# A change to a kernel

A Trainium2 kernel in raw Bass. Each change is traced through the code before it is run; then its result is given, and at the end why.

## The inputs

From the reference program:

~~~python
D_MODEL = 1024
BATCH = 1
SEQ = 512
DEPTH = 2
CHUNK = 64
QBLK = 128
POOL_WIDTH = D_MODEL
POOL_GROUPS = 4
POOL_GROUP = POOL_WIDTH // POOL_GROUPS
POOL_WINDOWS = (2, 4, 8, 16)
DIFF_QK_DIM = 128
DIFF_V_DIM = 2 * DIFF_QK_DIM
DIFF_HEADS = D_MODEL // DIFF_V_DIM
DIFF_QK_WIDTH = DIFF_HEADS * 2 * DIFF_QK_DIM
DIFF_V_WIDTH = DIFF_HEADS * DIFF_V_DIM
ROT_DIM = DIFF_QK_DIM // 4
ROPE_THETA = 500000.0
N_BRANCHES = 2
IN_WIDTH = POOL_WIDTH + 2 * DIFF_QK_WIDTH + DIFF_V_WIDTH + N_BRANCHES * D_MODEL
FFN_HIDDEN = -(-8 * D_MODEL // (3 * 256)) * 256
NORM_EPS = 1e-6
HEAD_DIM = 64
BRANCH_WIDTH = D_MODEL
N_BRANCH = 3
SSM_INNER = BRANCH_WIDTH
SSM_HEAD_DIM = 64
SSM_HEADS = SSM_INNER // SSM_HEAD_DIM
SSM_GROUPS = 4
SSM_HEADS_PER_GROUP = SSM_HEADS // SSM_GROUPS
SSM_STATE = 128
SSM_CONV_DIM = SSM_INNER + 2 * SSM_GROUPS * SSM_STATE
CONV_WIDTH = 4
SSD_CHUNK = 128
SWA_HEADS = BRANCH_WIDTH // HEAD_DIM
SWA_KV_HEADS = 4
SWA_GROUP = SWA_HEADS // SWA_KV_HEADS
def setup_inputs(seed=0):
    out = dict(first_inputs(seed))
    for name, value in second_inputs(seed + 1).items():
        if name != "x":
            out[name + "_2"] = value
    return out
def setup_inputs(seed=0):
    import zlib
    import numpy as np
    out = dict(_drawn_inputs(seed))
    spreads = {}
    factors = {'q_norm_g': 5.807,
     'k_norm_g': 5.933,
     'lam_k2': 4.165,
     'subln_g': 4.354,
     'pool_scale': 4.314,
     'norm2_g': 2.721,
     'conv_b_2': 41.787,
     'sinks_2': 64.0,
     'gate_bias_2': 15.19,
     'norm_w_2': 3.75,
     'd_skip_2': 64.0,
     'ssm_norm_w_2': 5.798,
     'f_bias_2': 64.0}
    for name, (base, spread) in spreads.items():
        noise = np.random.default_rng([zlib.crc32(name.encode()), seed]).standard_normal(out[name].shape)
        drawn = base * np.exp(spread * noise) if base else spread * noise
        out[name] = __import__('jax').numpy.asarray(drawn.astype(out[name].dtype))
    for name, factor in factors.items():
        out[name] = (out[name] * factor).astype(out[name].dtype)
    return out
~~~

## The kernel

This version passes the check below. Parts that the changes do not touch are left out, as marked.

~~~python
import math
from contextlib import ExitStack
import numpy as np
import concourse.bass as bass
from concourse import mybir
F32 = mybir.dt.float32
F32R = mybir.dt.float32r
I32 = mybir.dt.int32
ALU = mybir.AluOpType
ACT = mybir.ActivationFunctionType
AX = mybir.AxisListType
P = 128
D = 1024
S = 512
DEPTH = 2
KT = D // P
QB = S // P
# ... lines 18 to 37 left out
NEG = -1.0e30
# ... lines 39 to 75 left out
        self.engine, self.sem, self.apart, self.n, self.seen = engine, sem, apart, 0, 0
# ... lines 77 to 84 left out
    def done(self):
        self.engine.wait_ge(self.sem, self.n)
        self.seen = self.n
    def done_before(self, last):
        self.engine.wait_ge(self.sem, self.n - last)
def program(nc, weights, par1, par2, const, norm_gains, x_in, out, NWAVES=NWAVES):
    ctx = ExitStack()
    with ctx:
# ... lines 93 to 96 left out
        psum = ctx.enter_context(nc.psum_tensor("banks", [P, 8, S], F32))
        def bank(n, m=1):
# ... lines 99 to 110 left out
        causal = sb("causal", [P, P])
# ... lines 112 to 148 left out
        cols = sb("cols", [P, 2, QB, 16], F32, second)
        ends = sb("ends", [P, 3, QB, 16], F32, second)
        t3 = ExitStack()
        cbuf = sb("cbuf", [P, 4, 3 + S], F32, t3)
        xd2 = sb("xd2", [P, 3, 256], F32, t3)
        btok = sb("btok", [P, 3, P], F32, t3)
        cbs = sb("cbs", [P, S], F32, t3)
# ... lines 156 to 188 left out
        xdt = merged[:, 4:6, :].rearrange("p a n -> p (a n)").rearrange("p (c n) -> p c n", c=QB)
# ... lines 190 to 205 left out
        act_own, dve_own = sem("act_own"), sem("dve_own")
        s_proj = [sem(f"projected_{b}") for b in "abc"]
        sems = {}
        def s(name):
            if name not in sems:
                sems[name] = sem(name)
            return sems[name]
# ... lines 213 to 261 left out
        def _(pe):
# ... lines 263 to 266 left out
            def tile_product(dst, p, unit, hi, lo, ks, step=1, start=True, stop=True):
                for i, k in enumerate(ks):
                    w = slice((unit + i * step) * P, (unit + i * step + 1) * P)
                    last_k = i == len(ks) - 1
                    pe.matmul(dst, whi[p][:, w], hi[:, k, :], start=start and i == 0, stop=False)
                    pe.matmul(dst, whi[p][:, w], lo[:, k, :], start=False, stop=False)
                    mm = pe.matmul(dst, wlo[p][:, w], hi[:, k, :], start=False, stop=stop and last_k)
# ... lines 274 to 289 left out
            def filler(products):
                steps = [(dst, p, unit, k) for dst, p, unit in products for k in range(KT)]
                def fill(count):
                    for _ in range(count):
                        dst, p, unit, k = steps.pop(0)
                        mm = tile_product(dst, p, unit + k, xhi, xlo, [k], start=k == 0, stop=k == KT - 1)
                    return mm
                return fill
            def wave_s_blocks(p, blocks, between=None, ks=range(KT)):
                for b in blocks:
                    dst = psum[:, 2 + b // 2, (b % 2) * 256:(b % 2) * 256 + 256]
                    t = slice(b * P, (b + 1) * P)
                    for k in ks:
                        w = slice(k * 256, (k + 1) * 256)
                        pe.matmul(dst, xhi[:, k, t], whi[p][:, w], start=k == 0, stop=False)
                        pe.matmul(dst, xlo[:, k, t], whi[p][:, w], start=False, stop=False)
                        mm = pe.matmul(dst, xhi[:, k, t], wlo[p][:, w], start=False, stop=k == KT - 1)
# ... lines 307 to 309 left out
            def column_sums(dst, src, tiles):
                for b in range(QB):
                    for i, t in enumerate(tiles):
                        mm = pe.matmul(dst[:, b:b + 1], src[:, t, b * P:(b + 1) * P], ones[:, 0:1],
# ... lines 314 to 339 left out
            def output_waves(first, q, name, L, it, between=None, operand=(yhi, ylo)):
# ... lines 341 to 343 left out
                if between is not None:
# ... lines 345 to 352 left out
                    start_wave(first, q % 2)
# ... lines 354 to 358 left out
                    start_wave(first + 1, (q + 1) % 2)
# ... lines 360 to 362 left out
                for i in range(0 if between is None else 2, 4):
                    wave_t(first + i, (q + i) % 2, *operand, ready if i == 0 else None, last_first=i == 3)
# ... lines 365 to 367 left out
            with pe.Fori(0, DEPTH) as L:
# ... lines 369 to 395 left out
                def head(h, first):
# ... lines 397 to 399 left out
                    if not first:
                        outputs_read(it)
                    tile_product(bank(2), 1, 0, xhi, xlo, range(KT))
                    if not first:
                        tail(it - 1, 0)
                    tile_product(bank(3), 1, KT, xhi, xlo, range(KT)).then_inc(wave_done, 1)
                    if not first:
# ... lines 407 to 429 left out
                    def scores(u):
# ... lines 431 to 433 left out
                        dst = psum[:, 4 + u % 3, 0:(i + 1) * P]
                        pe.matmul(dst, qk[:, c, i * P:(i + 1) * P], qk[:, 2 + c, 0:(i + 1) * P], start=True, stop=True)\
# ... lines 436 to 443 left out
                    fill = filler([(bank(0), 0, 0), (bank(1), 0, KT)])
# ... lines 445 to 451 left out
                    fill(4)
# ... lines 453 to 455 left out
                    fill(4)
                    turn(2)
                    scores(7)
                    fill(5)
                    turn(3)
                    fill(2)
# ... lines 462 to 467 left out
                    fill(1).then_inc(wave_done, 1)
# ... lines 469 to 481 left out
                    start_wave(base + W_DOWN + i, p, banks=False)
                    for f in (4, 5, 0, 1, 2, 3, 6, 7) if stop else (4, 5, 6, 7, 2, 3, 0, 1):
                        if start and f == 2:
                            pe.wait_ge(drained[1], base + W_DOWN + 1)
                        if start and f == 0:
                            pe.wait_ge(drained[0], base + W_DOWN + 3)
                        for k2 in range(2):
                            w = slice((k2 * KT + f) * P, (k2 * KT + f + 1) * P)
                            pe.matmul(bank(f), whi[p][:, w], hhi[:, k0 + k2, :], start=start and k2 == 0, stop=False)
                            pe.matmul(bank(f), whi[p][:, w], hlo[:, k0 + k2, :], start=False, stop=False)
                            mm = pe.matmul(bank(f), wlo[p][:, w], hhi[:, k0 + k2, :], start=False,
                                           stop=stop and k2 == 1)
                        if stop and f in (5, 1, 3):
                            mm.then_inc(s("down_pair"), 1)
                    mm.then_inc(wave_done, 1)
                down(0, 1, 2, start=True)
                pe.wait_ge(s("hidden"), FT * (L + 1))
                apart(pe)
                with pe.Fori(0, 4) as j:
                    down(2 * j + 1, 0, 4 * j + 4)
                    down(2 * j + 2, 1, 4 * j + 6)
                down(9, 0, 20)
                down(10, 1, 0, stop=True)
            with pe.Fori(0, DEPTH) as L:
                base = L * N2 + DEPTH * N1
                raw_waves(L + 2 * DEPTH, base, 0, tiles(DOWN_ORDER),
                          {(0, 6): lambda: norm_sums(L + 2 * DEPTH, DOWN_ORDER), (1, 1): lambda: norm_spread(L + 2 * DEPTH)})
                def head_columns():
                    pe.wait_ge(s("head_rows"), L + 1)
                    pe.wait_ge(drained[0], base + W_SSM + 5)
                    apart(pe)
                    for a in range(2):
                        for c in range(QB):
                            src = (ya[0:16, 0, :] if a == 0 else cbs[0:16, :])[:, c * P:(c + 1) * P]
                            mm = pe.transpose(psum[:, 0, (a * QB + c) * 16:(a * QB + c + 1) * 16], src, ident[0:16, 0:16])
                    mm.then_inc(s("head_cols"), 1)
                def chunk_sums():
                    pe.wait_ge(s("cols_out"), L + 1)
                    pe.matmul(psum[:, 1, 0:64], cst[:, C_LAST:C_LAST + P], cols[:, 1, :, :].rearrange("p c h -> p (c h)"),
                              start=True, stop=True).then_inc(s("chunk_sums"), 1)
                def ssm_tail(it, step):
                    if step == 0:
                        pe.wait_ge(s("ya_added"), it + 1)
                        column_sums(psum[:, 4, 0:QB], dm, [0]).then_inc(s("ya_sums"), 1)
                    else:
                        pe.wait_ge(s("ya_diag"), it + 1)
                        pe.matmul(bank(5), ones, cbs[:, :], start=True, stop=True).then_inc(s("ya_spread"), 1)
                def ssm(g, first):
                    it = L * GROUPS + g
                    n = base + 4 * g + W_SSM
                    if not first:
                        start_wave(n, 1)
                        tile_product(bank(2), 1, 0, xhi, xlo, range(KT))
                        ssm_tail(it - 1, 0)
                        tile_product(bank(3), 1, KT, xhi, xlo, range(KT)).then_inc(wave_done, 1)
                        ssm_tail(it - 1, 1)
                    wave_t(n + 1, 0, xhi, xlo, normed(L + 2 * DEPTH) if first else None)
                    pe.wait_ge(s("ssm_ready"), it + 1)
                    start_wave(n + 2, 1)
                    tile_product(bank(2), 1, 0, xhi, xlo, range(KT))
                    fill = filler([(bank(3), 1, KT), (bank(0), 0, 0), (bank(1), 0, KT)])
                    fill(3)
                    if first:
                        head_columns()
                    fill(5).then_inc(wave_done, 1)
                    if first:
                        chunk_sums()
                    for t in range(3):
                        pe.wait_ge(s("conv"), 4 * it + t + 1)
                        for c in range(QB):
                            mm = pe.transpose(psum[:, 7 - t, c * P:(c + 1) * P], cv[:, t, c * P:(c + 1) * P], ident)
                        mm.then_inc(s("ssm_turned"), 1)
                    pe.wait_ge(s("conv"), 4 * it + 4)
                    for c in range(QB):
                        mm = pe.matmul(psum[:, 4, c * P:(c + 1) * P], cv[:, 2, c * P:(c + 1) * P], cv[:, 3, c * P:(c + 1) * P],
                                       start=True, stop=True)
                    mm.then_inc(s("ssm_turned"), 1)
                    start_wave(n + 3, 0)
                    fill(3)
                    pe.wait_ge(s("ssm_evac"), 2 * it + 2)
# ... lines 562 to 568 stand in the diff
                    mm.then_inc(s("states"), 1)
                    def rows(r):
                        if r == 0:
                            pe.wait_ge(s("decay_out"), it + 1)
                        if r >= 2:
                            pe.wait_ge(s("seg_read"), 16 * it + 4 * r - 4)
                        pe.matmul(bank(4 + r % 2), sel[:, r, :], cum[:, 0, :], start=True, stop=True).then_inc(s("seg"), 1)
# ... lines 576 to 581 stand in the diff
                        for c in range(QB):
                            for h in range(2):
                                r = 2 * t + h
                                mm = pe.matmul(psum[64 * h:64 * h + 64, 6, c * P:(c + 1) * P], xdt[:, c, r * 64:(r + 1) * 64],
                                               dm[:, h, c * P:(c + 1) * P], start=True, stop=True)
                        mm.then_inc(s("y_within"), 1)
                    def across(t):
                        for c in range(1, QB):
                            mm = pe.matmul(psum[:, 7, c * P:(c + 1) * P], hst[:, c - 1, t * P:(t + 1) * P],
                                           cv[:, 3, c * P:(c + 1) * P], start=True, stop=True)
                        mm.then_inc(s("y_across"), 1)
                    rows(0)
                    rows(1)
                    fill(6)
                    rows(2)
                    rows(3)
                    within(0)
                    across(0)
                    fill(6)
                    within(1)
                    across(1)
                    fill(1).then_inc(wave_done, 1)
                ssm(0, True)
                with pe.Fori(1, GROUPS) as g:
                    ssm(g, False)
                start_wave(base + W_Q, 1)
                tile_product(bank(2), 1, 0, xhi, xlo, range(KT))
                ssm_tail((L + 1) * GROUPS - 1, 0)
                tile_product(bank(3), 1, KT, xhi, xlo, range(KT)).then_inc(wave_done, 1)
                ssm_tail((L + 1) * GROUPS - 1, 1)
                def projection(first, b, between=None):
                    def ready(k):
                        if k == KT - 2:
                            pe.wait_ge(s("y_split"), (3 * L + b + 1) * GROUPS)
                    for i in range(4):
                        wave_t(first + i, i % 2, yhi, ylo, ready if i == 0 else None)
                        if i == 2 and between is not None:
                            between()
                swa = base + W_SWA
                def swa_turn_v(g):
                    pe.wait_ge(s("swa_kv"), L * GROUPS + g + 1)
                    for b in range(QB):
                        mm = pe.matmul(psum[:, 7, b * 64:(b + 1) * 64], swa_kv[64:128, b, :],
                                       cst[64:128, C_ID + 64:C_ID + 128], start=True, stop=True)
                    mm.then_inc(s("swa_v"), 1)
                def swa_fill(i):
                    w, kind, _, half = SWA_HALVES[i]
                    n, p, dst = swa + w, w % 2, bank(swa_bank(i))
                    if half == 0:
                        start_wave(n, p, banks=False)
                    if i < 2:
                        pe.wait_ge(drained[0], swa + 4)
                    elif i < 4:
                        pe.wait_ge(drained[1], swa + 4)
                    else:
                        q, count = swa_drained(i - 2)
                        pe.wait_ge(drained[q], swa + count)
                    mm = tile_product(dst, p, half * KT, xhi, xlo, range(KT))
                    mm.then_inc(wave_done if kind == "kv" or half else s("swa_half"), 1)
                def swa_scores(k):
                    g, m = divmod(k, SWA_PAIRS)
                    if m == 0:
                        pe.wait_ge(s("swa_roped"), 3 * (L * GROUPS + g) + 3)
                    if k:
                        pe.wait_ge(s("swa_probs"), 2 * SWA_STEPS * L + 2 * k)
                    r, hf = swa_unit(2 * k)
                    q = swa_q[g % 2]
                    for b in range(2):
                        blk = 2 * hf + b
                        k0 = max(blk - 1, 0) * P
                        for h in range(2):
                            o = 64 * h
                            mm = pe.matmul(psum[:, 4 + h, b * 256 + (0 if blk else P):(b + 1) * 256],
                                           q[o:o + 64, r // 2, blk * P:(blk + 1) * P], q[o:o + 64, 2, k0:(blk + 1) * P],
                                           start=True, stop=True)
                            if b:
                                mm.then_inc(s("swa_scores"), 1)
                def swa_turn(u):
                    pe.wait_ge(s("swa_weights"), 2 * SWA_STEPS * L + u + 1)
                    if u >= 2:
                        pe.wait_ge(s("swa_pt"), 2 * SWA_STEPS * L + u - 1)
                    for j in range(0 if swa_unit(u)[1] else 1, 4):
                        mm = pe.transpose(psum[:, 6 + u % 2, j * P:(j + 1) * P], pr2[:, u % 2, j * P:(j + 1) * P], ident)
                    mm.then_inc(s("swa_turned"), 1)
                def swa_output(k):
                    g, m = divmod(k, SWA_PAIRS)
                    r, hf = swa_unit(2 * k)
                    if m == 0:
                        pe.wait_ge(s("swa_read"), L * GROUPS + g + 1)
                        pe.wait_ge(s("swa_v_out"), L * GROUPS + g + 1)
                    pe.wait_ge(s("swa_pt"), 2 * SWA_STEPS * L + 2 * k + 2)
                    for b in range(2):
                        blk = 2 * hf + b
                        before = [a for a in range(2) if blk - 1 + a >= 0]
                        for a in before:
                            for h in range(2):
                                mm = pe.matmul(psum[64 * h:64 * h + 64, r // 2, blk * P:(blk + 1) * P],
# ... lines 679 to 783 left out
        def _(act):
            own = Steps(act, act_own, apart)
            def copy_hi(dst, src, name):
                act.activation(dst, src, ACT.Copy).then_inc(s(name), 1)
            def z_high(it, t):
                act.activation(xhi[:, t, :], x[:, t, :], ACT.Copy, scale=gains[:, bass.ds(KT * it + t, 1)])\
# ... lines 790 to 821 left out
            with act.Fori(0, DEPTH) as L:
# ... lines 823 to 844 left out
                with act.Fori(0, HEADS1) as h:
# ... lines 846 to 888 left out
                    copy_hi(yhi[:, bass.ds(2 * h, 2), :], merged[:, bass.ds(2 * h, 2), :], "merged_hi")
# ... lines 890 to 910 left out
            with act.Fori(0, DEPTH) as L:
# ... lines 912 to 942 left out
                def sums_hi():
                    act.wait_ge(s("head_rows"), L + 1)
                    apart(act)
                    for row in range(2):
                        r = slice(32 * row, 32 * row + 16)
                        act.activation(cum[r, row, :], cbs[r, :], ACT.Copy).then_inc(s("sums_hi"), 1)
                def end_decays():
                    act.wait_ge(s("chunk_sums"), L + 1)
                    act.wait_ge(s("end_gaps"), 2 * L + 1)
                    own(act.activation(ends[:, 0, :, :], ends[:, 0, :, :], ACT.Exp))
                    own(act.activation(ends[:, 1, :, :], psum[:, 1, 0:64].rearrange("p (c h) -> p c h", c=QB), ACT.Exp))
                    own.done()
                    act.nop().then_inc(s("end_decays"), 1)
                def gate(n, p, first_bank, dst, tile, name):
                    act.wait_ge(wave_done, n + 1)
                    own.begin()
                    for f in range(2):
                        own(act.activation(dst(f), bank(first_bank + f), ACT.Tanh, scale=0.5, bias=par[:, tile(f)]))
# ... lines 961 to 963 left out
                def ssm(g, first):
# ... lines 965 to 973 left out
                    if first:
# ... lines 975 to 987 left out
                    if first:
                        end_decays()
                    act.wait_ge(s("ssm_turned"), 4 * it + 3)
                    act.activation(btok[:, :, :], psum[:, 5, 0:3 * P].rearrange("p (c n) -> p c n", c=3), ACT.Copy)\
                       .then_inc(s("ssm_evac"), 1)
                    act.wait_ge(s("decay_rows"), it + 1)
                    act.activation(ea[:, :, :], bank(4, 2), ACT.Exp).then_inc(s("decay_out"), 1)
                    for r in range(4):
# ... lines 996 to 998 left out
                        for c in range(QB):
                            act.activation(dm[:, r % 2, c * P:(c + 1) * P], psum[:, 4 + r % 2, c * P:(c + 1) * P], ACT.Relu,
                                           scale=-1.0, bias=cols[:, 1, c, bass.ds(4 * g + r, 1)]).then_inc(s("seg_read"), 1)
# ... lines 1002 to 1009 left out
                    gate(n + 3, 0, 0, lambda f: sg[:, bass.ds(2 * g + f, 1), :], lambda f: bass.ds(2 * g + f + R_GB, 1), "gate_a")
                    act.wait_ge(s("ya_normed"), it + 1)
                    copy_hi(yhi[:, bass.ds(2 * g, 2), :], ya[:, :, :], "ya_hi")
# ... lines 1013 to 1036 left out
                def swa_kv_out(g, src):
                    own.begin()
                    own(act.activation(swa_kv[64:128, :, :], src[64:128, :].rearrange("p (c n) -> p c n", c=QB), ACT.Copy))
                    for half in range(2):
                        own(act.activation(swa_q[g % 2][64 * half:64 * half + 64, 2, :], src[0:64, :], ACT.Copy))
                    if g:
                        act.wait_ge(s("swa_roped"), 3 * (L * GROUPS + g) - 2)
                    for c in range(4):
                        source = 32 * (1 - c % 2)
                        own(act.activation(rot_k[32 * c:32 * c + 32, :], src[source:source + 32, :], ACT.Copy))
# ... lines 1047 to 1061 left out
                def swa_q_out(g, half, b):
# ... lines 1063 to 1066 left out
                    src = bank(b) if g else swa_q[0][:, half, :]
                    for c in range(4):
                        source = 32 * (c ^ 1)
                        own(act.activation(swa_rot(g, half)[32 * c:32 * c + 32, :], src[source:source + 32, :], ACT.Copy))
# ... lines 1071 to 1150 left out
                def half_out(w, half):
# ... lines 1152 to 1156 left out
                    src = bank(2 + half)
                    g, kind = divmod(w, 4)
                    to = (g + 1) % 2
                    if kind == 0 and g < GROUPS:
                        act.activation(fox_y[g % 2][:, half, :], src, ACT.Tanh, scale=0.5).then_inc(s("fox_z"), 1)
                    elif w >= 4 * GROUPS - 3:
                        f = 2 * (w - 4 * GROUPS + 3) + half
                        act.activation(sg[:, f, :], src, ACT.Tanh, scale=0.5, bias=par[:, R_GB + 16 + f:R_GB + 17 + f])\
                           .then_inc(drained[p], 1)
                    elif kind == 3:
                        act.activation(fox_v[to][:, 2 * half:2 * half + 2, :], src.rearrange("p (b n) -> p b n", b=2), ACT.Copy)\
                           .then_inc(drained[p], 1)
                    else:
                        act.activation(fox_q[to][:, 2 * kind - 2 + half, :], src, ACT.Copy).then_inc(drained[p], 1)
# ... lines 1171 to 1193 left out
        def _(dve):
# ... lines 1195 to 1210 left out
            def diagonals(dst, root):
                return dve.tensor_tensor(dst.rearrange("p (b t) -> p b t", t=P),
                                         ident[:, None, :].to_broadcast([P, QB, P]),
                                         root[:, :, None].to_broadcast([P, QB, P]), ALU.mult)
            def z_low(it, i, t):
                dve.wait_ge(s("z_hi"), KT * it + i + 1)
                dve.scalar_tensor_tensor(xlo[:, t, :], x[:, t, :], gains[:, bass.ds(KT * it + t, 1)],
                                         xhi[:, t, :].bitcast(F32), ALU.mult, ALU.subtract).then_inc(s("z_split"), 1)
            def raw_norm(it, between, early=None):
# ... lines 1220 to 1230 left out
                for t in range(KT):
                    if t >= 2:
                        dve.wait_ge(s("norm_split"), KT * it + t - 1)
                    dve.scalar_tensor_tensor(bank(6 + t % 2), x[:, t, :], gains[:, bass.ds(KT * it + t, 1)], bank(5),
# ... lines 1235 to 1250 left out
            def accumulate(it, j, order):
                first, t = order[0], tiles(order)[j + 1]
                if j:
                    dve.wait_ge(s("norm_added"), 7 * it + j)
                dve.tensor_tensor(merged[:, first, :], merged[:, first, :], merged[:, t, :], ALU.add)\
# ... lines 1256 to 1260 left out
            for first in drained:
                dve.sem_inc(first, 2)
            for first in (s("x_out"), s("x_out2"), s("pool_taken"), s("swa_read"), s("fox_read")):
                dve.sem_inc(first, 1)
# ... lines 1265 to 1273 left out
            dve.tensor_scalar(causal[:, :], mask_in, 0.0, None, ALU.is_ge).then_inc(s_setup, 1)
            with dve.Fori(0, DEPTH) as L:
                base = L * N1
                def first_pool():
                    dve.wait_ge(wave_done, base + 1)
                    dve.wait_ge(s("pool_taken"), 4 * L + 1)
                    dve.tensor_tensor(pb[0][:, :, 16:], bank(0, 2), spread[:, None, :].to_broadcast([P, 2, S]), ALU.mult)\
                       .then_inc(drained[0], 2)
                def first_gate():
                    dve.wait_ge(wave_done, base + 2)
                    own(dve.tensor_tensor(sg[:, 0:2, :], bank(2, 2), spread[:, None, :].to_broadcast([P, 2, S]), ALU.mult))
# ... lines 1285 to 1298 left out
                for g in range(4):
                    dve.wait_ge(drained[0], base + 2 * g + 4)
                    src = pb[0]
                    for k in range(g + 1):
                        dst = pb[1 + k % 2]
                        own(dve.tensor_tensor(dst[:, :, 16:], src[:, :, 16:], src[:, :, 16 - 2 ** k:16 + S - 2 ** k], ALU.add))
                        own.done()
                        src = dst
                    own(dve.scalar_tensor_tensor(ppool[:, :, :], src[:, :, 16:], 0.5 ** (g + 1), pb[0][:, :, 16:],
                                                 ALU.mult, ALU.subtract))
                    own(dve.tensor_tensor(pfix[:, :, :], src[:, :, 16:32],
                                          cst[:, None, C_ICNT + 16 * g:C_ICNT + 16 * g + 16].to_broadcast([P, 2, 16]),
# ... lines 1311 to 1342 left out
                with dve.Fori(0, HEADS1) as h:
# ... lines 1344 to 1346 left out
                    tab = [rot[0:64, a:a + 1, :].to_broadcast([64, 2, S]) for a in range(2)]
# ... lines 1348 to 1406 left out
                    own(dve.tensor_tensor(merged[:, bass.ds(2 * h, 2), :], merged[:, bass.ds(2 * h, 2), :], at[:, 2:4, :], ALU.add))
                    own.done()
                    dve.nop().then_inc(s("head_done"), 1)
                    t = bass.ds(2 * h, 2)
# ... lines 1411 to 1413 left out
                def residual(first, q, it, output, order):
                    for i, t in enumerate(order):
# ... lines 1416 to 1422 left out
                        dve.wait_ge(wave_done, first + i + 1)
# ... lines 1424 to 1497 left out
            own(dve.tensor_scalar(cum[:, :, :].rearrange("p a (b n) -> p (a b) n", b=2),
                                  cst[:, None, 0:256].to_broadcast([P, 4, 256]), 0.0, None, ALU.mult))
            own.done()
            with dve.Fori(0, DEPTH) as L:
# ... lines 1502 to 1508 left out
                def head_sums():
# ... lines 1510 to 1515 left out
                    own(dve.tensor_tensor_scan(cbs[0:48, :], keep, rates, 0.0, ALU.mult, ALU.add))
                    own.done()
                    dve.nop().then_inc(s("head_rows"), 1)
                def head_columns():
                    dve.wait_ge(s("head_cols"), L + 1)
                    own(dve.tensor_copy(cols[:, :, :, :].rearrange("p a c h -> p (a c h)"), psum[:, 0, 0:128]))
# ... lines 1522 to 1531 left out
                def sums_lo():
                    dve.wait_ge(s("sums_hi"), 2 * (L + 1))
                    hi, lo = (cum[0:16, 0, :], cum[32:48, 1, :]), (cum[32:48, 0, :], cum[0:16, 1, :])
                    for a, row in enumerate((cbs[0:16, :], cbs[32:48, :])):
                        own(dve.tensor_tensor(lo[a], row, hi[a].bitcast(F32), ALU.subtract))
                    own.done()
                    dve.nop().then_inc(s("end_gaps"), 1)
                def chunk_gaps():
                    dve.wait_ge(s("chunk_sums"), L + 1)
                    own(dve.tensor_tensor(ends[:, 0, :, :], psum[:, 1, 0:64].rearrange("p (c h) -> p c h", c=QB),
                                          cols[:, 1, :, :], ALU.subtract))
                    own.done()
                    dve.nop().then_inc(s("end_gaps"), 1)
                def chunk_ends():
                    dve.wait_ge(s("end_decays"), L + 1)
                    own(dve.tensor_tensor(ends[:, 2, :, :], ends[:, 0, :, :], cols[:, 0, :, :], ALU.mult))
                    own.done()
                def pick(g):
                    picked = cst[:, bass.ds(4 * g + C_SEL, 4), None]
                    own(dve.tensor_copy(sel[:, :, :], picked.to_broadcast([P, 4, P])))
                    own(dve.tensor_copy(selp[:, :].rearrange("p (h n) -> p h n", h=4), picked.to_broadcast([P, 4, 64])))
                def early():
                    layer_setup()
                    pick(0)
                    own.done()
                raw_norm(L + 2 * DEPTH, {0: first_heads}, early)
                dve.wait_ge(wave_done, base + 2)
                dve.tensor_tensor(cbuf[:, 0:2, 3:], bank(2, 2), spread[:, None, :].to_broadcast([P, 2, S]), ALU.mult)\
                   .then_inc(drained[1], 2)
                dve.wait_ge(drained[1], base + W_SSM + 3)
                dve.nop().then_inc(s("ssm_ready"), 1)
                def split_y(y, name, it, g):
                    dve.wait_ge(s(name + "_hi"), it + 1)
                    dve.tensor_tensor(ylo[:, bass.ds(2 * g, 2), :], y[:, :, :], yhi[:, bass.ds(2 * g, 2), :].bitcast(F32),
                                      ALU.subtract).then_inc(s("y_split"), 1)
                def ssm(g, first):
                    it = L * GROUPS + g
                    n = base + 4 * g + W_SSM
                    own.begin()
                    if not first:
                        pick(g)
                        own.done()
                        dve.nop().then_inc(s("ssm_ready"), 1)
                    first_group = first
                    def conv_pair(first, between):
                        taps = range(first, first + 2)
                        tile = lambda t: 2 * g + t if t < 2 else g + (8 if t == 2 else 12)
                        cw = lambda t, k: par[:, bass.ds(4 * tile(t) + (R_CW + k), 1)]
                        dve.wait_ge(drained[1 - first // 2], n + 3 + first)
                        for t in taps[1:2 - first // 2] if first_group else taps:
                            own(dve.tensor_scalar(conv_bank(t), cbuf[:, t, 3:3 + S], cw(t, 3), par[:, bass.ds(tile(t) + R_CB, 1)],
                                                  ALU.mult, ALU.add))
                        if first_group:
                            dve.wait_ge(s("conv_init"), 3 * L + first + 1)
                        between(0)
                        for k in (2, 1, 0):
                            for i, t in enumerate(taps):
                                if not (first_group and k == 2):
                                    own.done_before(1 if k or i == 0 else 0)
                                elif i == 1:
                                    own.done_before(1 if first == 0 else 0)
                                ins = dve.scalar_tensor_tensor(conv_bank(t), cbuf[:, t, k:k + S], cw(t, k), conv_bank(t),
                                                               ALU.mult, ALU.add)
                                if k:
                                    own(ins)
                                else:
                                    ins.then_inc(s("conv_sum"), 1)
                            between(3 - k)
                        own.done()
                    def silu(t):
                        dve.wait_ge(s("conv_tanh"), 4 * it + t + 1)
                        dve.scalar_tensor_tensor(cv[:, t, :], cbuf[:, t, 3:], 1.0, conv_bank(t), ALU.add, ALU.mult)\
                           .then_inc(s("conv"), 1)
                    conv_pair(0, lambda step: None)
                    if first:
                        silu(0)
                        silu(1)
                        head_sums()
                        conv_pair(2, lambda step: head_columns() if step == 2 else None)
                    else:
# ... lines 1612 to 1635 stand in the diff
                    for c in (1, 2):
                        before = psum[:, 6, 0:256] if c == 1 else hst[:, 1, :]
                        own(dve.tensor_tensor(hst[:, c, :].rearrange("p (h n) -> p h n", h=4),
                                              before.rearrange("p (h n) -> p h n", h=4),
                                              ends[:, 1, c, bass.ds(4 * g, 4)][:, :, None].to_broadcast([P, 4, 64]), ALU.mult))
                        own.done()
                        src = psum[:, 6, 256:512] if c == 1 else psum[:, 7, 0:256]
                        own(dve.tensor_tensor(hst[:, c, :], hst[:, c, :], src, ALU.add))
                        if c == 1:
                            own(dve.tensor_copy(hst[:, 0, :], psum[:, 6, 0:256]))
                            own.done_before(1)
                    own.done()
                    dve.nop().then_inc(s("hstate"), 1)
                    def decay(r):
                        dve.wait_ge(s("seg_exp"), 4 * it + r + 1)
                        if r == 0:
                            dve.wait_ge(s("ssm_evac"), 2 * it + 2)
                        dve.tensor_tensor(dm[:, r % 2, :], dm[:, r % 2, :], cbs[:, :], ALU.mult).then_inc(s("decayed"), 1)
                    def output(t):
                        dve.wait_ge(s("y_across"), 2 * it + t + 1)
                        own(dve.scalar_tensor_tensor(ya[:, t, :], cv[:, t, :], par[:, bass.ds(2 * g + t + R_DSK, 1)],
                                                     bank(6), ALU.mult, ALU.add))
                        own(dve.tensor_tensor(ea[:, t, P:], ea[:, t, P:], psum[:, 7, P:], ALU.mult))
                        own.done()
                        own(dve.tensor_tensor(ya[:, t, P:], ya[:, t, P:], ea[:, t, P:], ALU.add))
                        own.done()
                        dve.nop().then_inc(s("y_read"), 1)
                    decay(0)
                    decay(1)
                    dve.wait_ge(s("ya_z"), it + 1)
                    own(dve.scalar_tensor_tensor(zs, zs, 1.0, bank(2, 2), ALU.add, ALU.mult))
                    own.done()
                    dve.nop().then_inc(drained[1], 2)
                    output(0)
                    decay(2)
                    decay(3)
                    output(1)
                    own(dve.scalar_tensor_tensor(ya[:, :, :], zs, 0.5, ya[:, :, :], ALU.mult, ALU.mult))
                    own.done()
                    dve.nop().then_inc(s("ya_gated"), 1)
                    dve.wait_ge(s("ya_squared"), it + 1)
                    dve.tensor_tensor(dm[:, 0, :], dm[:, 0, :], dm[:, 1, :], ALU.add).then_inc(s("ya_added"), 1)
                    dve.wait_ge(s("ya_sums"), it + 1)
                    root = rsqrt(4, QB, 1.0 / 256)
                    diagonals(cbs[:, :], root).then_inc(s("ya_diag"), 1)
                    dve.wait_ge(s("ya_spread"), it + 1)
                    for t in range(2):
                        own(dve.scalar_tensor_tensor(ya[:, t, :], ya[:, t, :], par[:, bass.ds(2 * g + t + R_SN, 1)], bank(5),
                                                     ALU.mult, ALU.mult))
                    own.done()
                    dve.nop().then_inc(s("ya_normed"), 1)
                    split_y(ya, "ya", it, g)
                ssm(0, True)
                with dve.Fori(1, GROUPS) as g:
                    ssm(g, False)
                def project(first, b, gates, tmp):
                    with dve.Fori(0, 2) as j:
                        for p in range(2):
                            own.begin()
                            t = bass.ds(4 * j + 2 * p, 2)
                            dve.wait_ge(wave_done, first + 2 * j + p + 1)
                            own(dve.scalar_tensor_tensor(tmp, sg[:, t, :], 1.0, bank(2 * p, 2), ALU.add, ALU.mult))
                            own.done()
                            dve.nop().then_inc(drained[p], 2)
                            if b == 0:
                                own(dve.tensor_scalar(merged[:, t, :], tmp, 0.5, None, ALU.mult))
                            else:
                                own(dve.scalar_tensor_tensor(merged[:, t, :], tmp, 0.5, merged[:, t, :], ALU.mult, ALU.add))
                            own.done()
                    dve.nop().then_inc(s_proj[b], 1)
                swa = base + W_SWA
                def swa_rope(g, piece):
                    q = swa_q[g % 2][:, 2 if piece == 0 else piece - 1, :]
                    turned = rot_k if piece == 0 else swa_rot(g, piece - 1)
                    dve.wait_ge(s("swa_rotated"), 3 * (L * GROUPS + g) + piece + 1)
                    own(dve.tensor_tensor(turned, turned, rot[:, 1, :], ALU.mult))
                    own(dve.tensor_tensor(q, q, rot[:, 0, :], ALU.mult))
                    own.done()
                    dve.tensor_tensor(q, q, turned, ALU.add).then_inc(s("swa_roped"), 1)
                def swa_maxima(u):
# ... lines 1716 to 1902 left out
def pack2(i, d):
# ... lines 1904 to 1910 left out
    heads = np.zeros((D, P), np.float32)
    heads[:, 0:16], heads[:, 32:48] = part(3072, 16), part(8720, 16)
    waves = [features_out(np.concatenate([heads, kv(0)], 1))]
# ... lines 1914 to 1968 left out
def consts():
# ... lines 1970 to 1979 left out
    causal = np.where(row >= col, 0, NEG)
    c[:, C_WM1 + S - P:C_WM1 + S] = np.where(row // 64 >= col // 64, 0, NEG)
    c[:, C_WM2 + S - P:C_WM2 + S] = causal
    c[:, C_WM2 + WM_SWA:C_WM2 + WM_SWA + 2 * P] = np.concatenate([np.where(col > row, 0, NEG), causal], 1)
# ... lines 1984 to 2016 left out
~~~

## The check

Each version is built for the chip and then run in the instruction-level simulator with its race detector on. The run must end, and the outputs must be finite and agree with the reference within bounds. A version can fail by a data race, a semaphore race, a deadlock, NaN or inf, wrong values, a read of memory that it has not written, or a refusal by the build. The simulator fills memory that was never written with NaN and refuses most reads of bytes that still belong to an earlier tile.

## Change 1, to the kernel above

~~~diff
--- before.py
+++ after.py
@@ -562,7 +562,7 @@
                     for t in range(2):
                         mm = pe.matmul(bank(4 + t), selp[:, t * P:(t + 1) * P], cum[:, 0, :], start=True, stop=True)
                     mm.then_inc(s("decay_rows"), 1)
-                    pe.wait_ge(s("xdt"), it + 1)
+                    pe.wait_ge(s("xd2"), it + 1)
                     for c in range(3):
                         mm = pe.matmul(psum[:, 6 + c // 2, (c % 2) * 256:(c % 2) * 256 + 256], btok[:, c, :], xd2[:, c, :],
                                        start=True, stop=True)
@@ -576,6 +576,7 @@
                     def within(t):
                         if t == 0:
                             pe.wait_ge(s("hstate"), it + 1)
+                            pe.wait_ge(s("xdt"), it + 1)
                         else:
                             pe.wait_ge(s("y_read"), 2 * it + 1)
                         pe.wait_ge(s("decayed"), 4 * it + 2 * t + 2)
@@ -1612,24 +1613,32 @@
                         conv_pair(2, lambda step: silu(step) if step < 2 else None)
                     silu(2)
                     silu(3)
+                    def heads(a, c, t):
+                        src = cols[:, 0, 0:c, bass.ds(4 * g + 2 * t, 2)] if a == 0 else ends[:, 2, 0:c, bass.ds(4 * g + 2 * t, 2)]
+                        return src[:, :, :, None].to_broadcast([P, c, 2, 64])
+                    def turned(a, dst, c, t):
+                        dve.wait_ge(s("ssm_turned"), 4 * it + t + 1)
+                        own(dve.tensor_tensor(dst[:, 0:c, t * P:(t + 1) * P].rearrange("p c (h n) -> p c h n", h=2),
+                                              psum[:, 7 - t, 0:c * P].rearrange("p (c h n) -> p c h n", c=c, h=2),
+                                              heads(a, c, t), ALU.mult))
+                    def masked():
+                        dve.wait_ge(s("ssm_turned"), 4 * it + 4)
+                        dve.tensor_tensor(cbs[:, :].rearrange("p (c n) -> p c n", c=QB),
+                                          psum[:, 4, :].rearrange("p (c n) -> p c n", c=QB),
+                                          causal[:, None, :].to_broadcast([P, QB, P]), ALU.mult).then_inc(s("ssm_evac"), 1)
                     if first:
                         chunk_gaps()
                         sums_lo()
+                        masked()
                         chunk_ends()
-                    def heads(a, c, t):
-                        src = cols[:, 0, 0:c, bass.ds(4 * g + 2 * t, 2)] if a == 0 else ends[:, 2, 0:c, bass.ds(4 * g + 2 * t, 2)]
-                        return src[:, :, :, None].to_broadcast([P, c, 2, 64])
                     for t in range(2):
-                        if t:
-                            dve.wait_ge(s("ssm_turned"), 4 * it + 4)
-                            dve.tensor_tensor(cbs[:, :].rearrange("p (c n) -> p c n", c=QB),
-                                              psum[:, 4, :].rearrange("p (c n) -> p c n", c=QB),
-                                              causal[:, None, :].to_broadcast([P, QB, P]), ALU.mult).then_inc(s("ssm_evac"), 1)
-                        dve.wait_ge(s("ssm_turned"), 4 * it + t + 1)
-                        for a, dst, c in ((0, xdt, QB), (1, xd2, 3)):
-                            own(dve.tensor_tensor(dst[:, 0:c, t * P:(t + 1) * P].rearrange("p c (h n) -> p c h n", h=2),
-                                                  psum[:, 7 - t, 0:c * P].rearrange("p (c h n) -> p c h n", c=c, h=2),
-                                                  heads(a, c, t), ALU.mult))
+                        turned(1, xd2, 3, t)
+                        if not (first or t):
+                            masked()
+                    own.done()
+                    dve.nop().then_inc(s("xd2"), 1)
+                    for t in range(2):
+                        turned(0, xdt, QB, t)
                     own.done()
                     dve.nop().then_inc(s("xdt"), 1)
                     dve.wait_ge(s("states"), it + 1)
~~~

### Trace

1. The diff, hunk by hunk.
 - PE, before the states matmuls: `pe.wait_ge(s("xdt"), it + 1)` becomes `pe.wait_ge(s("xd2"), it + 1)`. Touches `btok`, `xd2`, banks 6 and 7.
 - PE, `within(0)`: gains `pe.wait_ge(s("xdt"), it + 1)`. Touches `xdt`, `dm`, bank 6.
 - DVE, `ssm`: `heads` moves up; new helpers `turned` and `masked`. In the first group `masked()` runs between `sums_lo()` and `chunk_ends()`; otherwise after the t = 0 `xd2` product. Both `xd2` products come first, then an increment of the new semaphore `xd2`, then both `xdt` products and the old increment of `xdt`. Touches `cbs`, banks 4, 6, 7, `ends`, `cols`.

2. Semaphore counts. `s("xd2")` is created on first use by name; one increment per `ssm` call, so after group it it stands at it + 1, matching the PE wait. `s("xdt")` still rises once per group. With it = 0, 1, 7 the waits are for 1, 2, 8. The name `xd2` also belongs to a tensor through `sb("xd2", ...)`. Whether a semaphore and a tensor may share a name is a builder matter; `sem` and `sb` are in omitted lines. The old code already has `sem`-made `xdt`, whose tensor is a view, while `cols`, `ends` have no same-named semaphore; however `s("hidden")` and similar do not settle it. No printed line shows a clash being refused.

3. Does PE read `xd2` complete? `turned(1, xd2, 3, t)` for t = 0 and 1 passes through `own`, then `own.done()` waits for `act_own`/`dve_own` at n, then the nop increments `xd2`. All `own` ops have completed by then. The nop follows a semaphore wait, so the nop is not a premature signal.

4. The states matmuls overwrite banks 6 and 7 with `start=True`. Bank index is `6 + c // 2`: c = 0 and 1 go to bank 6, columns 0:256 and 256:512; c = 2 goes to bank 7, columns 0:256. The transposed sources read by `turned` are `psum[:, 7 - t, ...]`: t = 0 is bank 7, t = 1 is bank 6. So banks 6 and 7 hold the transposed x tiles that both `xd2` and `xdt` need.

5. Question: is there anything that makes PE hold the states matmuls until the `xdt` products have read banks 7 and 6? Before the change the wait was on `xdt`, incremented after all four products, which covered every read of both banks. After it, the wait is `xd2`, incremented after only two. Next on DVE stand `turned(0, xdt, QB, 0)`, reading `psum[:, 7, 0:512]`, and `turned(0, xdt, QB, 1)`, reading `psum[:, 6, 0:512]`.

6. PE waits ahead of those matmuls: `ssm_turned` chain is its own; `pe.wait_ge(s("ssm_evac"), 2 * it + 2)` needs the `btok` copy on ScalarE and the `masked` product on VectorE. `masked` runs before the `xd2` increment in both cases: first group before `chunk_ends`, later groups after t = 0. Neither follows the `xdt` products. Then come the decay rows on banks 4 and 5, which have no further wait, then `wait_ge(xd2)`. The new `xdt` wait sits in `within(0)`, after the states matmuls, `rows(0..3)` and `fill(6)`. It cannot order what comes earlier on the PE queue.

7. Timeline for it = 0. DVE finishes `xd2`, increments to 1, and issues the t = 0 `xdt` product, 512 columns out of bank 7, then the t = 1 product out of bank 6. PE passes its wait at 1 and issues c = 0 into bank 6, columns 0:256, c = 1 into 256:512, c = 2 into bank 7, columns 0:256. DVE's reads of bank 7 (all 512 columns) and bank 6 (all 512) have no order with these writes. The fp32 DVE product with a PSUM operand runs at 1 element per cycle, about 0.5 us each, so the bank 6 read starts well after PE may begin writing it.

8. Which failure shows? The Trainium skill's PSUM page states that a TensorE write and a VectorE read of the same bank and quadrant need a semaphore between them, and that the hardware does not arbitrate. The race detector is on, so the unordered pair is what the check sees; the wrong `xdt` values would follow only later. The same holds for groups 1 to 3 and both layers.

9. Remaining places, briefly. In the first group `masked()` writes `cbs` after `sums_lo()`, which reads `cbs[0:16]` and `cbs[32:48]` and ends in `own.done()`. PE `head_columns` reads `cbs` for transposes; `head_cols` was awaited in DVE `head_columns`. ScalarE `sums_hi` read `cbs`, and `sums_lo` waits `sums_hi` at 2 * (L + 1). So that write is ordered. In later groups `cbs` was last read by PE's `ya_spread`, awaited by DVE in the previous group. `masked` waits `ssm_turned` at 4 * it + 4 as before.

10. `chunk_ends` waits `end_decays`, and `turned(1, ...)` reads `ends[:, 2]` after its `own.done()`. ScalarE's `end_decays` precedes its `btok` copy, and waits `chunk_sums` and `end_gaps`, both raised before `masked` blocks; PE raises `chunk_sums` before the transposes. No cycle arises. The 4-D operands are unchanged in shape, and the two inputs start at partition 0.

11. `xdt` aliases `merged[:, 4:6]`; its writes now come after PE's states start, but its only printed PE reader, `within`, waits `xdt`. That pair is closed for t = 0, and t = 1 follows on the same queue.

12. Weighing: semaphore counts, `cbs` order and deadlock freedom close. The open access is PE's states matmuls writing banks 6 and 7 while the moved `xdt` products still read them, with the only covering wait moved past the writes. This is met in the first group, on every schedule as an unordered pair. The forecast is a data race on PSUM reported by the race detector, ahead of any wrong values.

Verdict before the run: it fails with a data race (chance of passing: 4 in 100).

### Result

The version failed with a data race.

~~~text
PsumBankConflict: PSUM bank conflict (core 0): DVE READ(banks) and the earlier PE WRITE(banks) both use PSUM bank 7, partitions 0-31, and nothing orders them: the earlier instruction is PE instruction #6986 and engine DVE is only synchronized with PE instructions through #6972.
Prior Instruction I-2715 :  PE Matmult out=[dt.float32@banks_set+3584:[[4096, 128], [1, 256]]] in=[dt.float32@xd2_set+512:[[768, 128], [1, 256]], dt.float32@btok_set+256:[[384, 128], [1, 128]]] start_tensor_calc=True stop_tensor_calc=True tile_size=(128, 128) tile_position=(0, 0)  update:S[states]++1
Current Instruction I-10965 : DVE TensorTensor wait:S[ssm_turned]>=R[DVE_tmp_10895] out=[dt.float32@merged_set+2048:[[4096, 128], [256, 4], [1, 128]]] in=[dt.float32@banks_set+3584:[[4096, 128], [1, 512]], dt.float32@cols_set:[[128, 128], [16, 4], [1, 2], [0, 64]]] op=AluOpType.mult  update:S[dve_own]++1
~~~

## Trying a fix

Step 7 found it: PE #6986 (I-2715), the c = 2 states product, writes bank 7 against I-10965's t = 0 `xdt` read; DVE knows PE only through #6972. The repair must order each bank's `xdt` read before its states write; no printed bank is free to hold them elsewhere.

~~~diff
--- before.py
+++ after.py
@@ -565,4 +565,6 @@
                     pe.wait_ge(s("xd2"), it + 1)
                     for c in range(3):
+                        if c == 2:
+                            pe.wait_ge(s("xdt"), it + 1)
                         mm = pe.matmul(psum[:, 6 + c // 2, (c % 2) * 256:(c % 2) * 256 + 256], btok[:, c, :], xd2[:, c, :],
                                        start=True, stop=True)
@@ -1636,8 +1638,8 @@
                         if not (first or t):
                             masked()
+                    turned(0, xdt, QB, 1)
                     own.done()
                     dve.nop().then_inc(s("xd2"), 1)
-                    for t in range(2):
-                        turned(0, xdt, QB, t)
+                    turned(0, xdt, QB, 0)
                     own.done()
                     dve.nop().then_inc(s("xdt"), 1)
~~~

The `xd2` increment now follows every read of bank 6, so c = 0 and 1 may overwrite it; c = 2 waits for `xdt`, after the last read of bank 7. Both counts stay at one per group. The t = 0 `xdt` product needs only `ssm_turned`, so no cycle arises. The remaining risk is a fault hidden by the first, such as the earlier `masked` write or left-out bookkeeping in `Steps`; the printed order covers the visible uses, so passing is likely. Chance of passing: 90 in 100.

The patched version passed the check.

The run confirms that holding c = 0 and 1 for bank 6's reads and c = 2 for `xdt` removes the conflict; it was not run on a chip. The patch cures the fault, giving up the overlap of bank 6's `xdt` product with the states matmuls and of bank 7's with c = 2; c = 0 and 1 may still run beside bank 7's product.

## Why change 1 failed

The Trainium skill's PSUM page decides it: accesses of two engines to one bank and quadrant must be ordered. Before the change, PE's wait on `xdt` ahead of the matmuls gave that order, because the count rose only after all four products had read banks 6 and 7. A chip can be harmed: an overlap raises `PSUM_COLLISION`, and a late read gets overwritten values (not run).

The trace in hindsight. The forecast was right, and steps 4 to 6 decided it.

Step 11 is false in "its writes now come after PE's states start": in the changed version nothing orders the `xdt` products with the states matmuls in either direction.

Step 2's open doubt about one name for semaphore and tensor is settled for this checker: the program was built and PE passed the `xd2` wait. The first group of step 7 fits the operand `cols_set` with no offset, likely g = 0. The patched version passed, so the check found no second fault in it.

To carry over. When a producer's signal is split so that a consumer may start earlier, list what the consumer overwrites as well as what it reads: here the old `xdt` wait also guarded the last reads of the PSUM banks that the matmuls write.
